# A change to a kernel

A Trainium2 kernel in raw Bass. Each change is traced through the code before it is run; then its result is given, and at the end why.

## The inputs

From the reference program:

~~~python
D_MODEL = 1024
BATCH = 1
SEQ = 256
DEPTH = 2
N_MIXERS = 3
N_ATTN_LAYERS = len(range(0, DEPTH, N_MIXERS))
N_CONV_LAYERS = len(range(1, DEPTH, N_MIXERS))
N_SGU_LAYERS = len(range(2, DEPTH, N_MIXERS))
ATTN_HEADS = 8
ATTN_HEAD_DIM = D_MODEL // (2 * ATTN_HEADS)
Q_BLOCK = 128
REL_BUCKETS = 32
REL_MAX_DIST = 128
CONV_WIDTH = 3
SGU_CHUNK = 128
SGU_GROUPS = 8
SGU_GROUP_DIM = D_MODEL // SGU_GROUPS
PEER_HEADS = 8
PEER_NKEYS = 128
PEER_EXPERTS = PEER_NKEYS * PEER_NKEYS
PEER_KEY_DIM = 256
PEER_HALF = PEER_KEY_DIM // 2
PEER_TOPK = 16
PEER_TOKEN_BLOCK = 128
EPS = 1e-6
kernel_name = "hybrid_diffattn_shortconv_gmlp_peer"
F32 = jnp.float32
_drawn_inputs = setup_inputs
def setup_inputs(seed: int = 0) -> dict:
    key = jax.random.key(seed)
    ks = iter(jax.random.split(key, 32))
    D = D_MODEL
    NA, NC, NS = N_ATTN_LAYERS, N_CONV_LAYERS, N_SGU_LAYERS
    DH = ATTN_HEAD_DIM
    def nrm(shape, scale):
        return jax.random.normal(next(ks), shape, F32) * scale
    return {
        "x": nrm((BATCH, SEQ, D), 1.0),
        "rel_bias": nrm((REL_BUCKETS, ATTN_HEADS), 0.5),
        "norm_mix": 1.0 + nrm((DEPTH, D), 0.02),
        "norm_ffn": 1.0 + nrm((DEPTH, D), 0.02),
        "attn_w_qkv": nrm((NA, D, 3 * D), D ** -0.5),
        "attn_q_gain": 1.0 + nrm((NA, DH), 0.02),
        "attn_k_gain": 1.0 + nrm((NA, DH), 0.02),
        "attn_lam_q1": nrm((NA, DH), 0.1),
        "attn_lam_k1": nrm((NA, DH), 0.1),
        "attn_lam_q2": nrm((NA, DH), 0.1),
        "attn_lam_k2": nrm((NA, DH), 0.1),
        "attn_sub_gain": 1.0 + nrm((NA, 2 * DH), 0.02),
        "attn_w_o": nrm((NA, D, D), D ** -0.5),
        "conv_w_in": nrm((NC, D, 3 * D), D ** -0.5),
        "conv_w": nrm((NC, CONV_WIDTH, D), CONV_WIDTH ** -0.5),
        "conv_w_out": nrm((NC, D, D), D ** -0.5),
        "sgu_w_in": nrm((NS, D, 2 * D), D ** -0.5),
        "sgu_v_gain": 1.0 + nrm((NS, D), 0.02),
        "sgu_w_s": nrm((NS, SGU_GROUPS, SGU_CHUNK, SGU_CHUNK), SGU_CHUNK ** -0.5),
        "sgu_b_s": 1.0 + nrm((NS, SGU_GROUPS, SGU_CHUNK), 0.02),
        "sgu_w_out": nrm((NS, D, D), D ** -0.5),
        "peer_w_q": nrm((DEPTH, D, PEER_HEADS * PEER_KEY_DIM), D ** -0.5),
        "peer_keys": nrm((DEPTH, PEER_HEADS, 2, PEER_NKEYS, PEER_HALF), PEER_HALF ** -0.5),
        "peer_u": nrm((DEPTH, PEER_EXPERTS, D), D ** -0.5),
        "peer_v": nrm((DEPTH, PEER_EXPERTS, D), 0.25),
    }
def setup_inputs(seed=0):
    import zlib
    import numpy as np
    out = dict(_drawn_inputs(seed))
    spreads = {}
    factors = {'attn_lam_q2': 2.799, 'attn_lam_k2': 5.201, 'attn_lam_k1': 2.87}
    for name, (base, spread) in spreads.items():
        noise = np.random.default_rng([zlib.crc32(name.encode()), seed]).standard_normal(out[name].shape)
        drawn = base * np.exp(spread * noise) if base else spread * noise
        out[name] = __import__('jax').numpy.asarray(drawn.astype(out[name].dtype))
    for name, factor in factors.items():
        out[name] = (out[name] * factor).astype(out[name].dtype)
    return out
~~~

## The kernel

This version passes the check below. Parts that the changes do not touch are left out, as marked.

~~~python
import math
from contextlib import ExitStack
import numpy as np
import concourse.bass as bass
from concourse import mybir
F32 = mybir.dt.float32
U32 = mybir.dt.uint32
I32 = mybir.dt.int32
ALU = mybir.AluOpType
ACT = mybir.ActivationFunctionType
AX = mybir.AxisListType
P = 128
D = 1024
SEQ = 256
DEPTH = 2
KT = D // P
HEADS = 8
DH = 64
BUCKETS = 32
MAX_DIST = 128
PH = 8
TOPK = 16
NKEYS = 128
EXPERTS = NKEYS * NKEYS
# ... lines 25 to 30 stand in the diff
EPS = 1e-6
LAM_INIT = 0.8 - 0.6 * math.exp(-0.3 * 0)
FAR = 383
GELU_C = math.sqrt(2.0 / math.pi)
LOW = -3.0e38
# ... lines 36 to 46 left out
def stage_uses(n):
    layer, block = divmod(n, 2)
    pp = [f"in{c}" for c in range(6)]
    tt = ["x0", "x1"]
    ss = []
    if n == 0:
        tt += [f"spread{c}" for c in range(4)]
    if layer == 0:
        tt += ["q0", "q1", "k0", "k1"]
        for c in range(2):
            ss += [f"logits{pair}{m}" for pair in (2 * c, 2 * c + 1) for m in range(2)]
            tt += [f"attn{c}{kb}" for kb in range(block + 1)]
            pp += [f"pv{c}"]
        tt += ["y0", "y1"]
# ... lines 61 to 79 stand in the diff
        self.number = {key: i for i, key in enumerate(order)}
    def bank(self, *key):
        return self.banks[self.number[key] % 2]
    def read_sem(self, *key):
        return self.read[self.number[key] % 2]
    def written_sem(self, *key):
        return self.written[self.number[key] % 2]
    def times(self, *key):
        return self.number[key] // 2
def build(nc, x, rel_bias, norm_mix, norm_ffn, w_qkv, q_gain, k_gain, lam_q1, lam_k1, lam_q2, lam_k2,
          sub_gain, w_o, conv_w_in, conv_w, conv_w_out, peer_w_q, peer_keys, peer_u, peer_v, one_hot, out):
    with ExitStack() as ctx:
        def sb(name, shape, dt=F32):
            return ctx.enter_context(nc.sbuf_tensor(name, shape, dt))
        def psum(name):
            return ctx.enter_context(nc.psum_tensor(name, [P, 512], F32))
        def sem(name):
            return ctx.enter_context(nc.semaphore(name))
        bias_dram = nc.dram_tensor("bias_by_distance", (HEADS, FAR + 1), F32, kind="Internal").ap()
        h = sb("h", [P, 2, D])
        xn = sb("xn", [P, D])
        xf = sb("xf", [P, 2, D])
        xT = sb("xT", [P, KT, P])
        yT = sb("yT", [P, KT, P])
        gain_mix = sb("gain_mix", [P, D])
        gain_ffn = sb("gain_ffn", [P, D])
        ident = sb("ident", [P, P])
        reverse = sb("reverse", [P, P])
        wring = sb("wring", [P, 2, KT * CHUNK])
        rows = sb("rows", [P, 3 * D])
        kT = sb("kT", [P, HEADS * SEQ + 16])
        vrows = sb("vrows", [P, 2, D])
        qTa = sb("qTa", [P, HEADS, P])
        bias = sb("bias", [P, HEADS, SEQ])
        ex = sb("ex", [P, 8, SEQ])
        attn = sb("attn", [P, 4, SEQ])
        aT = sb("aT", [P, 2, 4, P])
        scratch = sb("scratch", [P, 2 * D])
        qT = sb("qT", [P, 4, P])
        keysT = sb("keysT", [P, 2 * PH, NKEYS])
        score = sb("score", [P, 4, NKEYS])
        cand = sb("cand", [P, 2, TOPK, TOPK])
        pick = sb("pick", [P, 2, TOPK * TOPK])
        top = sb("top", [P, 2 * PH, TOPK])
# ... lines 124 to 131 stand in the diff
        row_f = sb("row_f", [P, 2, 2 * TOPK])
        idx_f = sb("idx_f", [P, 2 * TOPK])
        idx = sb("idx", [P, WINDOWS * SLOTS], U32)
        idx_now = sb("idx_now", [P, 2, 4 * GROUP], U32)
        gates = sb("gates", [P, WINDOWS * SLOTS])
# ... lines 137 to 139 left out
        root = sb("root", [P, 32])
        root_t = sb("root_t", [P, 32])
        mx = sb("mx", [P, 8])
        sums = sb("sums", [P, 8])
# ... lines 144 to 147 left out
        subg = sb("subg", [P, P])
# ... lines 149 to 170 left out
        pp, tt, ss = pools["pp"], pools["tt"], pools["ss"]
        loads = [(n, *what) for n in range(WINDOWS) for what in stage_loads(n)]
        load_no = {key: i for i, key in enumerate(loads)}
        x_in = [sem("x_in0"), sem("x_in1")]
        gains_in = [sem("gains_in0"), sem("gains_in1")]
# ... lines 176 to 178 left out
        w_in = [sem("w_in0"), sem("w_in1")]
        ident_made = sem("ident_made")
        consts_made = sem("consts_made")
        xn_ready = sem("xn_ready")
        qk_ready = sem("qk_ready")
        logit_max = sem("logit_max")
        exps = sem("exps")
        attn_ready = sem("attn_ready")
        y_ready = sem("y_ready")
        yT_ready = sem("yT_ready")
        z_ready = sem("z_ready")
        score_used = sem("score_used")
        idx_ready = sem("idx_ready")
        best_ready = sem("best_ready")
        best_exp = sem("best_exp")
# ... lines 194 to 215 left out
        zT = kT[:, 0:KT * (SEQ + 2)].rearrange("p (c t) -> p c t", c=KT)
        kTh = kT[:, 0:HEADS * SEQ].rearrange("p (h t) -> p h t", h=HEADS)
# ... lines 218 to 223 left out
        def copied(eng, pool, *keys):
            for key in keys:
                eng.wait_ge(pool.read_sem(*key), pool.times(*key) + 1)
        def written(eng, pool, *key):
            eng.wait_ge(pool.written_sem(*key), pool.times(*key) + 1)
        block = ctx.enter_context(nc.Block())
# ... lines 230 to 258 left out
        def _(pool):
# ... lines 260 to 278 left out
            def quarter_windows(pair, first):
                for q in range(2):
                    pool.wait_ge(idx_ready, 2 * pair + (q + 1))
                    if not first:
                        for r in range(RING):
                            pool.wait_ge(v_in[r], 16 * 16 * pair + 128 * (q - 2) + 128)
                    nc.gpsimd.tensor_copy(idx_now[:, q, :], idx[:, bass.ds(64 * pair + 32 * q, 32)]).then_inc(idx_copied, 1)
                    pool.wait_ge(idx_copied, 2 * pair + (q + 1))
# ... lines 287 to 296 left out
            for j in range(GROUP):
                last = WINDOWS * SLOTS - GROUP + j
                gather(v_dram, ring_v, v_used, v_in, last, False, 64 - GROUP + j)
        @block.tensor
        def _(pe):
            def take(pool, *key):
                if pool.times(*key):
                    pe.wait_ge(pool.read_sem(*key), pool.times(*key))
                return pool.bank(*key)
            def project(n, what, c, src):
                i = load_no[(n, what, c)]
                pe.wait_ge(w_in[i % 2], 16 * (i // 2 + 1))
                use = f"{what}{c}"
                bank = take(pp, n, use)
                for k in range(KT):
                    mm = nc.tensor.matmul(bank[:, :], src[:, k, :], wslot(i)[:, k, :], start=(k == 0), stop=(k == KT - 1))
                mm.then_inc(pp.written_sem(n, use), 1)
            def transpose4(n, use, tiles):
                bank = take(tt, n, use)
# ... lines 316 to 416 stand in the diff
                tt.written_sem("start", "convw"), 1)
# ... lines 418 to 438 stand in the diff
                    src = pool.bank(n, use)[:, :]
# ... lines 440 to 493 stand in the diff
                nc.scalar.activation(gelu_e[:, :], gelu_b[:, :], ACT.Exp, scale=-2.0 * GELU_C).then_inc(gelu_exp, 1)
                act.wait_ge(weight_ready, s + 1)
                for j in range(GROUP):
                    if not (isinstance(s, int) and s == 0):
                        act.wait_ge(v_used, s * GROUP + (j + 1 - GROUP))
                    nc.scalar.activation(diag[:, j, :], ident[:, :], ACT.Copy, scale=weight[:, j:j + 1]).then_inc(diag_ready, 1)
            act.dma_start(h[:, 1, :], x_dram[1]).then_inc(x_in[1], 16)
            act.dma_start(gain_ffn[:, :], norm_ffn[0:1, :].partition_broadcast(P)).then_inc(gains_in[0], 16)
# ... lines 502 to 509 left out
            for dst, src in small:
                act.dma_start(dst, src).then_inc(small_in, 16)
            act.wait_ge(lam_sum, 2)
            nc.scalar.activation(lam_s[:, :], lam_s[:, :], ACT.Exp).then_inc(lam_exp, 1)
            act.wait_ge(consts_made, 4)
            act.dma_start(bias_dram, bias_rows[:, :]).then_inc(bias_out, 16)
# ... lines 516 to 532 stand in the diff
            done = [0]
            def link(ins):
                done[0] += 1
                ins.then_inc(dve_step, 1)
                dve.wait_ge(dve_step, done[0])
            def rms(src3, count, dim):
                sq = scratch[:, 0:count * dim].rearrange("p (c d) -> p c d", d=dim)
                link(nc.vector.tensor_tensor(sq, src3, src3, ALU.mult))
                link(nc.vector.tensor_reduce(stat[:, 0:count], sq, AX.X, ALU.add))
                link(nc.vector.tensor_scalar(stat[:, 0:count], stat[:, 0:count], 1.0 / dim, EPS, ALU.mult, ALU.add))
                v, y, t = stat[:, 0:count], root[:, 0:count], root_t[:, 0:count]
                link(nc.vector.tensor_scalar(y.bitcast(U32), v.bitcast(U32), 1, None, ALU.logical_shift_right))
                link(nc.vector.tensor_scalar(y.bitcast(U32), y.bitcast(U32), -1.0, float(0x5F3759DF), ALU.mult, ALU.add))
                for _ in range(3):
                    link(nc.vector.tensor_tensor(t, y, y, ALU.mult))
                    link(nc.vector.tensor_tensor(t, t, v, ALU.mult))
                    link(nc.vector.tensor_scalar(t, t, -0.5, 1.5, ALU.mult, ALU.add))
                    link(nc.vector.tensor_tensor(y, y, t, ALU.mult))
            def norm(b, gain, dst):
# ... lines 552 to 554 left out
                dve.sem_inc(xn_ready, 1)
            def finish(window):
                b = window % 2
                dve.wait_ge(v_used, SLOTS * (window + 1))
                for half in range(2):
                    hh = h[:, b, half * 512:(half + 1) * 512]
                    link(nc.vector.tensor_tensor(hh, hh, acc[half][:, :], ALU.add))
# ... lines 562 to 591 stand in the diff
                a = scratch[:, 0:D].rearrange("p (c t) -> p c t", c=KT)
                t = scratch[:, D:2 * D].rearrange("p (c t) -> p c t", c=KT)
                for w in range(3):
                    tap = cw[:, w * KT:(w + 1) * KT].unsqueeze(2).to_broadcast([P, KT, P])
                    link(nc.vector.tensor_tensor(a if w == 0 else t, zT[:, :, b * P + w:b * P + w + P], tap, ALU.mult))
                    if w:
# ... lines 598 to 626 stand in the diff
                    link(nc.vector.tensor_tensor(cand[:, j, :, :], s0, s1, ALU.add))
                flat = [cand[:, j, :, :].rearrange("p a c -> p (a c)") for j in range(2)]
                top16(flat, [best[:, 2 * c + j, :] for j in range(2)], [pos[:, j * TOPK:(j + 1) * TOPK] for j in range(2)])
# ... lines 630 to 640 left out
                    link(nc.vector.tensor_reduce(row_f[:, side_no, :], one, AX.X, ALU.add))
                link(nc.vector.tensor_scalar(idx_f[:, :], row_f[:, 0, :], float(NKEYS), float(layer * EXPERTS), ALU.mult, ALU.add))
                link(nc.vector.tensor_tensor(idx_f[:, :], idx_f[:, :], row_f[:, 1, :], ALU.add))
# ... lines 644 to 696 stand in the diff
                        hh = h[:, b, c * CHUNK:(c + 1) * CHUNK]
# ... lines 698 to 714 stand in the diff
                dve.wait_ge(gelu_step, s * 5 + 1)
                nc.vector.scalar_tensor_tensor(out=gelu_b[:, :], in0=gelu_a[:, :], scalar=1.0, in1=dots[:, :],
                                               op0=ALU.add, op1=ALU.mult).then_inc(gelu_arg, 1)
                nc.vector.tensor_tensor(dots_g[:, :], dots[:, :], gates[:, bass.ds(s * GROUP, GROUP)], ALU.mult).then_inc(gelu_step, 1)
                dve.wait_ge(gelu_exp, s + 1)
                nc.vector.tensor_scalar(gelu_e[:, :], gelu_e[:, :], 1.0, None, ALU.add).then_inc(gelu_step, 1)
# ... lines 721 to 723 left out
                if not fresh:
                    dve.wait_ge(diag_ready, s * GROUP)
                nc.vector.tensor_tensor(weight[:, :], gelu_e[:, :], dots_g[:, :], ALU.mult).then_inc(gelu_step, 1)
                dve.wait_ge(gelu_step, s * 5 + 5)
                dve.sem_inc(weight_ready, 1)
# ... lines 729 to 732 left out
            dve.sem_inc(consts_made, 1)
            link(nc.vector.tensor_scalar(qg[:, 0:1], qg[:, 0:1], DH ** -0.5, None, ALU.mult))
            dve.sem_inc(consts_made, 1)
            link(nc.vector.tensor_scalar(subg[:, :], subg[:, :], 1.0 - LAM_INIT, None, ALU.mult))
            for i in range(2):
                pair = lam4[:, 2 * i, :]
                link(nc.vector.tensor_tensor(pair, pair, lam4[:, 2 * i + 1, :], ALU.mult))
                link(nc.vector.tensor_reduce(lam_s[:, i:i + 1], pair, AX.X, ALU.add))
                dve.sem_inc(lam_sum, 1)
# ... lines 742 to 746 left out
            dve.sem_inc(tt.read_sem("start", "convw"), 1)
            written(dve, tt, "start", "bias")
# ... lines 749 to 765 stand in the diff
        'peer_keys', 'peer_u', 'peer_v']
def kernel(**inputs):
# ... lines 768 to 780 left out
~~~

## The check

Each version is built for the chip and then run in the instruction-level simulator with its race detector on. The run must end, and the outputs must be finite and agree with the reference within bounds. A version can fail by a data race, a semaphore race, a deadlock, NaN or inf, wrong values, a read of memory that it has not written, or a refusal by the build. The simulator fills memory that was never written with NaN and refuses most reads of bytes that still belong to an earlier tile. The race detector takes semaphore waits and drains, with what follows from them, as order. Queue order serves between TensorE's matmuls and transposes, except in the row-tile case below; on another engine it does not order a compute instruction's write after an earlier compute instruction's read, whatever the distance. It also counts as data races, when nothing orders them, two engines on one PSUM bank and 32-partition quadrant, reads included; two matmuls from different row tiles of one tiling mode into one bank and quadrant; and two Pool instructions in which different Q7 cores both read or both write the same 16 partitions, the cores being counted from each operand's start partition. A wait on an engine's compute instruction covers its earlier compute instructions. Most reads of SBUF or PSUM bytes last written under another tensor's name are refused, padding included.

## Change 1, to the kernel above

~~~diff
--- before.py
+++ after.py
@@ -25,6 +25,8 @@
 SLOTS = PH * TOPK
 GROUP = 8
 GROUPS = SLOTS // GROUP
+TICKS = 2 * GROUPS
+LATE = 6
 RING = 4
 WINDOWS = DEPTH * (SEQ // P)
 CHUNK = 512
@@ -61,19 +63,16 @@
     else:
         tt += ["z0", "z1", "g0", "g1"]
     pp += ["out0", "out1"]
-    tt += ["f0", "f1"]
     if block == 0:
         tt += [f"keys{c}" for c in range(4)]
-    for c in range(4):
-        pp += [f"wq{c}"]
-        tt += [f"qt{c}"]
-        ss += [f"score{c}"]
+    tt += ["f0", "f1"]
+    pp += [f"wq{c}" for c in range(4)]
+    tt += [f"qt{c}" for c in range(4)]
+    ss += [f"score{c}" for c in range(4)]
     return pp, tt, ss
 def stage_loads(n):
-    loads = [("in", c) for c in range(6)] + [("out", c) for c in range(2)]
-    if n % 2 == 0:
-        loads += [("keys", 0)]
-    return loads + [("wq", c) for c in range(4)]
+    keys = [("keys", 0)] if n % 2 == 0 else []
+    return [("in", c) for c in range(6)] + keys + [(what, c) for what, cs in (("out", 2), ("wq", 4)) for c in range(cs)]
 class Pool:
     def __init__(self, banks, written, read, order):
         self.banks, self.written, self.read = banks, written, read
@@ -124,8 +123,8 @@
         top_i = sb("top_i", [P, 2 * PH, TOPK], U32)
         top_f = sb("top_f", [P, 2 * PH, TOPK])
         best = sb("best", [P, PH, TOPK])
-        best_e = sb("best_e", [P, PH, TOPK])
-        best_s = sb("best_s", [P, PH])
+        best_e = sb("best_e", [P, 2, TOPK])
+        best_s = sb("best_s", [P, 2])
         pos = sb("pos", [P, 2 * TOPK], U32)
         pos2 = sb("pos2", [P, 2, 2 * TOPK], U32)
         pos_f = sb("pos_f", [P, 2, 2 * TOPK])
@@ -316,101 +315,117 @@
                 for j, tile in enumerate(tiles):
                     t = nc.tensor.transpose(bank[:, j * P:(j + 1) * P], tile, ident[:, :])
                 t.then_inc(tt.written_sem(n, use), 1)
-            def side(n, g):
+            def tiles(src, first):
+                return [src[:, (first + j) * P:(first + j + 1) * P] for j in range(4)]
+            def logits(n, pair):
+                nk = (n + 1) * P
+                for m in range(2):
+                    use = f"logits{pair}{m}"
+                    bank = take(ss, n, use)
+                    for i in range(2):
+                        mm = nc.tensor.matmul(bank[:, i * SEQ:i * SEQ + nk], qTa[m * DH:(m + 1) * DH, 2 * pair + i, :],
+                                              kTh[m * DH:(m + 1) * DH, 2 * pair + i, 0:nk], start=True, stop=True)
+                    mm.then_inc(ss.written_sem(n, use), 1)
+            def turn_attention(n, c):
+                pe.wait_ge(attn_ready, 2 * n + c + 1)
+                for kb in range(n + 1):
+                    transpose4(n, f"attn{c}{kb}", [attn[:, i, kb * P:(kb + 1) * P] for i in range(4)])
+            def mix_values(n, c):
+                copied(pe, tt, *((n, f"attn{c}{kb}") for kb in range(n + 1)))
+                copied(pe, pp, *((m, f"in{k}") for m in range(n + 1) for k in (4, 5)))
+                bank = take(pp, n, f"pv{c}")
+                for i in range(4):
+                    head = 4 * c + i
+                    for kb in range(n + 1):
+                        mm = nc.tensor.matmul(bank[:, i * P:(i + 1) * P], aT[:, kb, i, :],
+                                              vrows[:, kb, head * P:(head + 1) * P], start=(kb == 0), stop=(kb == n))
+                mm.then_inc(pp.written_sem(n, f"pv{c}"), 1)
+            def side(n, q):
                 layer, b = divmod(n, 2)
-                if g == 1:
+                if q == 2:
                     pe.wait_ge(xn_ready, 2 * n + 1)
                     for c in range(2):
-                        transpose4(n, f"x{c}", [xn[:, (4 * c + j) * P:(4 * c + j + 1) * P] for j in range(4)])
-                if g == 3 and n == 0:
+                        transpose4(n, f"x{c}", tiles(xn, 4 * c))
+                if 2 <= q <= 7:
+                    if q == 2:
+                        copied(pe, tt, (n, "x0"), (n, "x1"))
+                    project(n, "in", q - 2, xT)
+                if q == 5 and n == 0:
                     pe.wait_ge(bias_in, 16)
                     pe.wait_ge(ident_made, 2)
                     for c in range(4):
                         bank = take(tt, n, f"spread{c}")
                         nc.tensor.matmul(bank[:, :], reverse[:, :], ex[:, 2 * c:2 * c + 2, :].rearrange("p h k -> p (h k)"),
                                          start=True, stop=True).then_inc(tt.written_sem(n, f"spread{c}"), 1)
-                chunks = {1: [0], 2: [1, 2], 3: [3, 4], 4: [5]}
-                for c in chunks.get(g, []):
-                    copied(pe, tt, (n, "x0"), (n, "x1"))
-                    project(n, "in", c, xT)
-                if g == 4 and layer == 0:
+                if q == 8 and layer == 0:
                     pe.wait_ge(qk_ready, n + 1)
-                    for part, at in (("q", 0), ("k", D)):
+                    for part, first in (("q", 0), ("k", KT)):
                         for c in range(2):
-                            transpose4(n, f"{part}{c}", [rows[:, at + (4 * c + j) * P:at + (4 * c + j + 1) * P] for j in range(4)])
-                if g == 4 and layer == 1:
+                            transpose4(n, f"{part}{c}", tiles(rows, first + 4 * c))
+                if q == 9 and layer == 1:
                     pe.wait_ge(z_ready, b + 1)
-                    for part, at in (("z", D), ("g", 0)):
+                    for part, first in (("z", KT), ("g", 0)):
                         for c in range(2):
-                            transpose4(n, f"{part}{c}", [rows[:, at + (4 * c + j) * P:at + (4 * c + j + 1) * P] for j in range(4)])
-                if g in (5, 6) and layer == 0:
-                    c = g - 5
-                    nk = (b + 1) * P
-                    copied(pe, tt, *((n, f"{part}{k}") for part in "qk" for k in range(2)))
-                    for pair in (2 * c, 2 * c + 1):
-                        for m in range(2):
-                            use = f"logits{pair}{m}"
-                            bank = take(ss, n, use)
-                            for i in range(2):
-                                mm = nc.tensor.matmul(bank[:, i * SEQ:i * SEQ + nk], qTa[m * DH:(m + 1) * DH, 2 * pair + i, :],
-                                                      kTh[m * DH:(m + 1) * DH, 2 * pair + i, 0:nk], start=True, stop=True)
-                            mm.then_inc(ss.written_sem(n, use), 1)
-                    pe.wait_ge(attn_ready, 2 * n + c + 1)
-                    for kb in range(b + 1):
-                        transpose4(n, f"attn{c}{kb}", [attn[:, i, kb * P:(kb + 1) * P] for i in range(4)])
-                    copied(pe, tt, *((n, f"attn{c}{kb}") for kb in range(b + 1)))
-                    copied(pe, pp, (n, "in4"), (n, "in5"))
-                    bank = take(pp, n, f"pv{c}")
-                    for i in range(4):
-                        head = 4 * c + i
-                        for kb in range(b + 1):
-                            mm = nc.tensor.matmul(bank[:, i * P:(i + 1) * P], aT[:, kb, i, :],
-                                                  vrows[:, kb, head * P:(head + 1) * P], start=(kb == 0), stop=(kb == b))
-                    mm.then_inc(pp.written_sem(n, f"pv{c}"), 1)
-                if g == 7:
+                            transpose4(n, f"{part}{c}", tiles(rows, first + 4 * c))
+                if layer == 0:
+                    if q in (9, 10, 12, 13):
+                        if q == 9:
+                            copied(pe, tt, *((n, f"{part}{k}") for part in "qk" for k in range(2)))
+                        logits(n, {9: 0, 10: 1, 12: 2, 13: 3}[q])
+                    if q in (13, 16):
+                        turn_attention(n, (q - 13) // 3)
+                    if q in (14, 17):
+                        mix_values(n, (q - 14) // 3)
+                if q == 19 and layer == 0:
+                    pe.wait_ge(y_ready, n + 1)
+                    for c in range(2):
+                        transpose4(n, f"y{c}", tiles(rows, 4 * c))
+                out_at = 19 if layer == 0 else 12
+                if q == out_at:
                     if layer == 0:
-                        pe.wait_ge(y_ready, n + 1)
-                        for c in range(2):
-                            transpose4(n, f"y{c}", [rows[:, (4 * c + j) * P:(4 * c + j + 1) * P] for j in range(4)])
                         copied(pe, tt, (n, "y0"), (n, "y1"))
                     else:
                         pe.wait_ge(yT_ready, b + 1)
-                    for c in range(2):
-                        project(n, "out", c, yT)
-                if g == 9:
+                    project(n, "out", 0, yT)
+                if q == out_at + 1:
+                    project(n, "out", 1, yT)
+                if q == 11 - layer and b == 0:
+                    i = load_no[(n, "keys", 0)]
+                    pe.wait_ge(w_in[i % 2], 16 * (i // 2 + 1))
+                    for c in range(4):
+                        transpose4(n, f"keys{c}", tiles(wring[:, i % 2, :], 4 * c))
+                if q == 22:
                     pe.wait_ge(xn_ready, 2 * n + 2)
                     for c in range(2):
-                        transpose4(n, f"f{c}", [xf[:, b, (4 * c + j) * P:(4 * c + j + 1) * P] for j in range(4)])
-                    if b == 0:
-                        i = load_no[(n, "keys", 0)]
-                        pe.wait_ge(w_in[i % 2], 16 * (i // 2 + 1))
-                        for c in range(4):
-                            transpose4(n, f"keys{c}", [wring[:, i % 2, (4 * c + j) * P:(4 * c + j + 1) * P] for j in range(4)])
-                if 9 <= g <= 12:
-                    c = g - 9
+                        transpose4(n, f"f{c}", tiles(xf[:, b, :], 4 * c))
                     copied(pe, tt, (n, "f0"), (n, "f1"))
-                    project(n, "wq", c, xT)
+                    project(n, "wq", 0, xT)
+                turn_at = {23: 0, 24: 1, 26: 2, 28: 3}
+                if q in turn_at:
+                    c = turn_at[q]
                     copied(pe, pp, (n, f"wq{c}"))
-                    transpose4(n, f"qt{c}", [rows[:, (4 * c + j) * P:(4 * c + j + 1) * P] for j in range(4)])
+                    transpose4(n, f"qt{c}", tiles(rows, 4 * c))
+                    if c < 3:
+                        project(n, "wq", c + 1, xT)
                     copied(pe, tt, (n, f"qt{c}"), (2 * layer, f"keys{c}"))
                     bank = take(ss, n, f"score{c}")
                     for j in range(4):
                         mm = nc.tensor.matmul(bank[:, j * P:(j + 1) * P], qT[:, j, :], keysT[:, 4 * c + j, :], start=True, stop=True)
                     mm.then_inc(ss.written_sem(n, f"score{c}"), 1)
-            def add_experts(group, first, last):
-                for j in range(GROUP):
+            def add_experts(group, slots, first, last):
+                for j in slots:
                     pe.wait_ge(v_in[j % RING], group * 32 + 16 * (j // RING + 1))
                     pe.wait_ge(diag_ready, group * GROUP + (j + 1))
                     for half in range(2):
                         mm = nc.tensor.matmul(acc[half][:, :], diag[:, j, :], ring_v[:, j % RING, half * 512:(half + 1) * 512],
                                               start=(first and j == 0), stop=(last and j == GROUP - 1))
                     mm.then_inc(v_used, 1)
-            def step(s):
+            def step(s, half):
                 if s > 0:
                     g = s - 1
-                    if g % GROUPS == 0 and g:
+                    if g % GROUPS == 0 and g and half == 0:
                         pe.wait_ge(acc_read, g // GROUPS)
-                    add_experts(g, g % GROUPS == 0, g % GROUPS == GROUPS - 1)
+                    add_experts(g, HALVES[half], g % GROUPS == 0, g % GROUPS == GROUPS - 1)
             pe.wait_ge(ident_made, 1)
             pe.wait_ge(small_in, SMALL * 16)
             nc.tensor.transpose(tt.bank("start", "convw")[:, 0:24], cw_rows[:, :], ident[0:24, 0:24]).then_inc(
@@ -418,21 +433,18 @@
             pe.wait_ge(dve_step, 1)
             nc.tensor.matmul(tt.bank("start", "bias")[0:HEADS, 0:FAR + 1], rel[:, :], hot[:, :], start=True, stop=True).then_inc(
                 tt.written_sem("start", "bias"), 1)
-            for g in range(GROUPS):
-                side(0, g)
-            for n in range(WINDOWS - 1):
-                for g in range(GROUPS):
-                    step(n * GROUPS + g)
-                    side(n + 1, g)
-            last = (WINDOWS - 1) * GROUPS
-            step(last)
-            step(last + 1)
-            with nc.tensor.Fori(last + 1, last + GROUPS - 1) as group:
-                add_experts(group, False, False)
-            step(last + GROUPS)
+            for q in range(TICKS - LATE):
+                side(0, q)
+            for tick in range((WINDOWS - 1) * TICKS + LATE):
+                step(tick // 2, tick % 2)
+                side(*divmod(tick + TICKS - LATE, TICKS))
+            alone = ((WINDOWS - 1) * TICKS + LATE) // 2
+            with nc.tensor.Fori(alone - 1, WINDOWS * GROUPS - 1) as group:
+                add_experts(group, range(GROUP), False, False)
+            add_experts(WINDOWS * GROUPS - 1, range(GROUP), False, True)
         @block.scalar
         def _(act):
-            def side(n, g):
+            def side(n, q):
                 layer, b = divmod(n, 2)
                 def copy(pool, use, dst, scale=1.0):
                     written(act, pool, n, use)
@@ -440,54 +452,63 @@
                     if len(dst.shape) == 3:
                         src = src.rearrange("p (a c) -> p a c", a=4)
                     nc.scalar.activation(dst, src, ACT.Copy, scale=scale).then_inc(pool.read_sem(n, use), 1)
-                if g == 1:
+                if q == 2:
                     for c in range(2):
                         copy(tt, f"x{c}", xT[:, 4 * c:4 * c + 4, :])
-                chunks = {1: [0], 2: [1, 2], 3: [3, 4], 4: [5]}
-                for c in chunks.get(g, []):
+                if 2 <= q <= 7:
+                    c = q - 2
                     if layer == 0 and c >= 4:
                         copy(pp, f"in{c}", vrows[:, b, (c - 4) * CHUNK:(c - 3) * CHUNK])
                     else:
                         copy(pp, f"in{c}", rows[:, c * CHUNK:(c + 1) * CHUNK])
-                if g == 4 and layer == 0:
+                if q == 8 and layer == 0:
                     act.wait_ge(consts_made, 3)
                     for c in range(2):
                         copy(tt, f"q{c}", qTa[:, 4 * c:4 * c + 4, :], qg[:, 0:1])
                     for c in range(2):
                         copy(tt, f"k{c}", kTh[:, 4 * c:4 * c + 4, b * P:(b + 1) * P], qg[:, 1:2])
-                if g == 4 and layer == 1:
+                if q == 9 and layer == 1:
                     for c in range(2):
                         copy(tt, f"z{c}", zT[:, 4 * c:4 * c + 4, 2 + b * P:2 + (b + 1) * P])
                     for c in range(2):
                         copy(tt, f"g{c}", qTa[:, 4 * c:4 * c + 4, :])
-                if g in (5, 6) and layer == 0:
-                    c = g - 5
-                    nk = (b + 1) * P
-                    act.wait_ge(logit_max, 2 * n + c + 1)
-                    for i in range(8):
-                        nc.scalar.activation(ex[:, i, 0:nk], ex[:, i, 0:nk], ACT.Exp, bias=mx[:, i:i + 1],
-                                             accum_out=sums[:, i:i + 1]).then_inc(exps, 1)
-                    for kb in range(b + 1):
-                        copy(tt, f"attn{c}{kb}", aT[:, kb, :, :])
-                    copy(pp, f"pv{c}", rows[:, c * CHUNK:(c + 1) * CHUNK])
-                if g == 7 and layer == 0:
-                    for c in range(2):
-                        copy(tt, f"y{c}", yT[:, 4 * c:4 * c + 4, :])
-                if g == 9:
+                if layer == 0:
+                    if q in (11, 14):
+                        c = (q - 11) // 3
+                        nk = (b + 1) * P
+                        act.wait_ge(logit_max, 2 * n + c + 1)
+                        for i in range(8):
+                            nc.scalar.activation(ex[:, i, 0:nk], ex[:, i, 0:nk], ACT.Exp, bias=mx[:, i:i + 1],
+                                                 accum_out=sums[:, i:i + 1]).then_inc(exps, 1)
+                    if q in (13, 16):
+                        c = (q - 13) // 3
+                        for kb in range(b + 1):
+                            copy(tt, f"attn{c}{kb}", aT[:, kb, :, :])
+                    if q in (14, 17):
+                        c = (q - 14) // 3
+                        copy(pp, f"pv{c}", rows[:, c * CHUNK:(c + 1) * CHUNK])
+                    if q == 19:
+                        for c in range(2):
+                            copy(tt, f"y{c}", yT[:, 4 * c:4 * c + 4, :])
+                if q == 11 - layer and b == 0:
+                    for c in range(4):
+                        copy(tt, f"keys{c}", keysT[:, 4 * c:4 * c + 4, :])
+                if q == 22:
                     for c in range(2):
                         copy(tt, f"f{c}", xT[:, 4 * c:4 * c + 4, :])
-                    if b == 0:
-                        for c in range(4):
-                            copy(tt, f"keys{c}", keysT[:, 4 * c:4 * c + 4, :])
-                if 9 <= g <= 12:
-                    c = g - 9
-                    copy(pp, f"wq{c}", rows[:, c * CHUNK:(c + 1) * CHUNK])
+                    copy(pp, "wq0", rows[:, 0:CHUNK])
+                turn_at = {23: 0, 24: 1, 26: 2, 28: 3}
+                if q in turn_at:
+                    c = turn_at[q]
                     copy(tt, f"qt{c}", qT[:, :, :])
+                    if c < 3:
+                        copy(pp, f"wq{c + 1}", rows[:, (c + 1) * CHUNK:(c + 2) * CHUNK])
                     if 4 * n + c:
                         act.wait_ge(score_used, 4 * n + c)
                     copy(ss, f"score{c}", score[:, :, :])
-                if g == 13:
-                    act.wait_ge(best_ready, n + 1)
+                if q in (25, 27, 29, 31):
+                    c = (q - 25) // 2
+                    act.wait_ge(best_ready, 4 * n + c + 1)
                     nc.scalar.activation(best_e[:, :, :], best_e[:, :, :], ACT.Exp).then_inc(best_exp, 1)
             def step(s):
                 act.wait_ge(gelu_arg, s + 1)
@@ -516,17 +537,19 @@
             act.wait_ge(bias_out, 16)
             spread = bass.AP(tensor=bias_dram.tensor, offset=0, ap=[[1, P], [FAR + 1, HEADS], [1, SEQ]])
             act.dma_start(ex[:, :, :], spread).then_inc(bias_in, 16)
-            for g in range(GROUPS):
-                side(0, g)
-            for n in range(WINDOWS - 1):
-                for g in range(GROUPS):
-                    step(n * GROUPS + g)
-                    side(n + 1, g)
-                    if n == 1 and g == 0:
-                        act.wait_ge(xn_ready, 4)
-                        act.dma_start(gain_mix[:, :], norm_mix[1:2, :].partition_broadcast(P)).then_inc(gains_in[1], 16)
-                        act.dma_start(gain_ffn[:, :], norm_ffn[1:2, :].partition_broadcast(P)).then_inc(gains_in[1], 16)
-            with nc.scalar.Fori((WINDOWS - 1) * GROUPS, WINDOWS * GROUPS) as s:
+            for q in range(TICKS - LATE):
+                side(0, q)
+            for tick in range((WINDOWS - 1) * TICKS + LATE):
+                if tick % 2:
+                    step(tick // 2)
+                n, q = divmod(tick + TICKS - LATE, TICKS)
+                side(n, q)
+                if n == 2 and q == 0:
+                    act.wait_ge(xn_ready, 4)
+                    act.dma_start(gain_mix[:, :], norm_mix[1:2, :].partition_broadcast(P)).then_inc(gains_in[1], 16)
+                    act.dma_start(gain_ffn[:, :], norm_ffn[1:2, :].partition_broadcast(P)).then_inc(gains_in[1], 16)
+            alone = ((WINDOWS - 1) * TICKS + LATE) // 2
+            with nc.scalar.Fori(alone, WINDOWS * GROUPS) as s:
                 step(s)
         @block.vector
         def _(dve):
@@ -562,30 +585,34 @@
                 dve.sem_inc(acc_read, 1)
                 if window >= WINDOWS - 2:
                     dve.sem_inc(h_done, 1)
-            def attention(n, c):
-                b = n
-                nk = (b + 1) * P
+            def add_bias(n, pair):
+                nk = (n + 1) * P
                 first_key = SEQ - nk
-                for k in range(4):
-                    pair, m = 2 * c + k // 2, k % 2
+                for m in range(2):
                     key = (n, f"logits{pair}{m}")
                     written(dve, ss, *key)
                     src = ss.bank(*key)[:, :].rearrange("p (i k) -> p i k", i=2)[:, :, 0:nk]
-                    at = 4 * (k // 2) + m
+                    at = 4 * (pair % 2) + m
                     link(nc.vector.tensor_tensor(ex[:, at:at + 3:2, 0:nk], src,
                                                  bias[:, 2 * pair:2 * pair + 2, first_key:first_key + nk], ALU.add))
                     dve.sem_inc(ss.read_sem(*key), 1)
-                link(nc.vector.tensor_reduce(mx[:, :], ex[:, :, 0:nk], AX.X, ALU.max))
+            def negative_max(n):
+                link(nc.vector.tensor_reduce(mx[:, :], ex[:, :, 0:(n + 1) * P], AX.X, ALU.max))
                 link(nc.vector.tensor_scalar(mx[:, :], mx[:, :], -1.0, None, ALU.mult))
                 dve.sem_inc(logit_max, 1)
+            def difference(n, c):
+                nk = (n + 1) * P
                 dve.wait_ge(exps, 8 * (2 * n + c + 1))
                 link(nc.vector.reciprocal(sums[:, :], sums[:, :]))
                 second = sums[:, :].rearrange("p (i m) -> p i m", m=2)[:, :, 1]
                 link(nc.vector.tensor_scalar(second, second, neg_lam[:, 0:1], None, ALU.mult))
                 for i in range(4):
-                    link(nc.vector.tensor_scalar(ex[:, 2 * i + 1, 0:nk], ex[:, 2 * i + 1, 0:nk], sums[:, 2 * i + 1:2 * i + 2], None, ALU.mult))
-                    link(nc.vector.scalar_tensor_tensor(out=attn[:, i, 0:nk], in0=ex[:, 2 * i, 0:nk], scalar=sums[:, 2 * i:2 * i + 1],
-                                                        in1=ex[:, 2 * i + 1, 0:nk], op0=ALU.mult, op1=ALU.add))
+                    last = nc.vector.tensor_scalar(ex[:, 2 * i + 1, 0:nk], ex[:, 2 * i + 1, 0:nk], sums[:, 2 * i + 1:2 * i + 2], None, ALU.mult)
+                link(last)
+                for i in range(4):
+                    last = nc.vector.scalar_tensor_tensor(out=attn[:, i, 0:nk], in0=ex[:, 2 * i, 0:nk], scalar=sums[:, 2 * i:2 * i + 1],
+                                                          in1=ex[:, 2 * i + 1, 0:nk], op0=ALU.mult, op1=ALU.add)
+                link(last)
                 dve.sem_inc(attn_ready, 1)
             def convolve(b):
                 copied(dve, tt, *((2 + b, f"{part}{k}") for part in "zg" for k in range(2)))
@@ -598,29 +625,30 @@
                         link(nc.vector.tensor_tensor(a, a, t, ALU.add))
                 link(nc.vector.tensor_tensor(yT[:, :, :], a, qTa[:, :, :], ALU.mult))
                 dve.sem_inc(yT_ready, 1)
-            def route(n, c):
-                layer = n // 2
+            def top16(values, tops, indices):
+                for v, t in zip(values, tops):
+                    last = nc.vector.max(t[:, 0:8], v)
+                link(last)
+                for v, t, i in zip(values, tops, indices):
+                    last = nc.vector.max_index(i[:, 0:8], t[:, 0:8], v)
+                link(last)
+                for v, t in zip(values, tops):
+                    last = nc.vector.match_replace(v, t[:, 0:8], v, LOW)
+                link(last)
+                for v, t in zip(values, tops):
+                    last = nc.vector.max(t[:, 8:16], v)
+                link(last)
+                for v, t, i in zip(values, tops, indices):
+                    last = nc.vector.max_index(i[:, 8:16], t[:, 8:16], v)
+                link(last)
+            def best_keys(n, c):
                 copied(dve, ss, (n, f"score{c}"))
                 hp = range(4 * c, 4 * c + 4)
-                def top16(values, tops, indices):
-                    for v, t in zip(values, tops):
-                        last = nc.vector.max(t[:, 0:8], v)
-                    link(last)
-                    for v, t, i in zip(values, tops, indices):
-                        last = nc.vector.max_index(i[:, 0:8], t[:, 0:8], v)
-                    link(last)
-                    for v, t in zip(values, tops):
-                        last = nc.vector.match_replace(v, t[:, 0:8], v, LOW)
-                    link(last)
-                    for v, t in zip(values, tops):
-                        last = nc.vector.max(t[:, 8:16], v)
-                    link(last)
-                    for v, t, i in zip(values, tops, indices):
-                        last = nc.vector.max_index(i[:, 8:16], t[:, 8:16], v)
-                    link(last)
                 top16([score[:, j, :] for j in range(4)], [top[:, k, :] for k in hp], [top_i[:, k, :] for k in hp])
                 dve.sem_inc(score_used, 1)
                 link(nc.vector.tensor_copy(top_f[:, 4 * c:4 * c + 4, :], top_i[:, 4 * c:4 * c + 4, :]))
+            def best_pairs(n, c):
+                layer = n // 2
                 for j in range(2):
                     s0 = top[:, 4 * c + 2 * j, :].unsqueeze(2).to_broadcast([P, TOPK, TOPK])
                     s1 = top[:, 4 * c + 2 * j + 1, :].unsqueeze(1).to_broadcast([P, TOPK, TOPK])
@@ -644,53 +672,59 @@
                 at = n * SLOTS + c * 2 * TOPK
                 link(nc.vector.tensor_copy(idx[:, at:at + 2 * TOPK], idx_f[:, :]))
                 dve.sem_inc(idx_ready, 1)
-            def gate(n):
-                link(nc.vector.tensor_tensor(best_e[:, :, :], best[:, :, :], best[:, :, 0:1].to_broadcast([P, PH, TOPK]), ALU.subtract))
+            def gate(n, c):
+                pair = best[:, 2 * c:2 * c + 2, :]
+                link(nc.vector.tensor_tensor(best_e[:, :, :], pair, pair[:, :, 0:1].to_broadcast([P, 2, TOPK]), ALU.subtract))
                 dve.sem_inc(best_ready, 1)
-                dve.wait_ge(best_exp, n + 1)
+                dve.wait_ge(best_exp, 4 * n + c + 1)
                 link(nc.vector.tensor_reduce(best_s[:, :], best_e[:, :, :], AX.X, ALU.add))
                 link(nc.vector.reciprocal(best_s[:, :], best_s[:, :]))
-                g3 = gates[:, n * SLOTS:(n + 1) * SLOTS].rearrange("p (h k) -> p h k", h=PH)
-                link(nc.vector.tensor_tensor(g3, best_e[:, :, :], best_s[:, :].unsqueeze(2).to_broadcast([P, PH, TOPK]), ALU.mult))
-            def side(n, g):
+                at = n * SLOTS + c * 2 * TOPK
+                g3 = gates[:, at:at + 2 * TOPK].rearrange("p (h k) -> p h k", h=2)
+                link(nc.vector.tensor_tensor(g3, best_e[:, :, :], best_s[:, :].unsqueeze(2).to_broadcast([P, 2, TOPK]), ALU.mult))
+            def side(n, q):
                 layer, b = divmod(n, 2)
-                if g == 0:
-                    if layer:
-                        finish(n - 2)
+                if q == 1:
                     if layer == 0:
                         dve.wait_ge(x_in[b], 16)
                     dve.wait_ge(gains_in[layer], 32)
                     norm(b, gain_mix, xn[:, :])
-                if n == 0 and g == 3:
-                    for k in range(4):
-                        key = (n, f"spread{k}")
+                if q == 5 and n == 0:
+                    for c in range(4):
+                        key = (n, f"spread{c}")
                         written(dve, tt, *key)
-                        link(nc.vector.tensor_copy(bias[:, 2 * k:2 * k + 2, :].rearrange("p h k -> p (h k)"), tt.bank(*key)[:, :]))
+                        link(nc.vector.tensor_copy(bias[:, 2 * c:2 * c + 2, :].rearrange("p h k -> p (h k)"), tt.bank(*key)[:, :]))
                         dve.sem_inc(tt.read_sem(*key), 1)
-                if g == 4 and layer == 0:
-                    copied(dve, pp, *((n, f"in{c}") for c in range(4)))
-                    qk = rows[:, 0:2 * D].rearrange("p (c d) -> p c d", d=DH)
-                    rms(qk, 32, DH)
-                    link(nc.vector.tensor_tensor(qk, qk, root[:, 0:32].unsqueeze(2).to_broadcast([P, 32, DH]), ALU.mult))
-                    dve.sem_inc(qk_ready, 1)
-                if g == 4 and layer == 1:
-                    if b == 0:
-                        link(nc.vector.memset(zT[:, :, 0:2], 0.0))
-                    copied(dve, pp, *((n, f"in{c}") for c in range(2, 6)))
-                    link(nc.vector.tensor_tensor(rows[:, D:2 * D], rows[:, D:2 * D], rows[:, 2 * D:3 * D], ALU.mult))
-                    dve.sem_inc(z_ready, 1)
-                if g in (5, 6) and layer == 0:
-                    attention(n, g - 5)
-                if g == 5 and layer == 1:
-                    convolve(b)
-                if g == 7 and layer == 0:
-                    copied(dve, pp, (n, "pv0"), (n, "pv1"))
-                    o3 = rows[:, 0:D].rearrange("p (h d) -> p h d", h=HEADS)
-                    rms(o3, HEADS, P)
-                    link(nc.vector.tensor_tensor(o3, o3, root[:, 0:HEADS].unsqueeze(2).to_broadcast([P, HEADS, P]), ALU.mult))
-                    link(nc.vector.tensor_tensor(o3, o3, subg[:, :].unsqueeze(1).to_broadcast([P, HEADS, P]), ALU.mult))
-                    dve.sem_inc(y_ready, 1)
-                if g == 8:
+                if layer == 0:
+                    if q == 6:
+                        copied(dve, pp, *((n, f"in{c}") for c in range(4)))
+                        qk = rows[:, 0:2 * D].rearrange("p (c d) -> p c d", d=DH)
+                        rms(qk, 32, DH)
+                        link(nc.vector.tensor_tensor(qk, qk, root[:, 0:32].unsqueeze(2).to_broadcast([P, 32, DH]), ALU.mult))
+                        dve.sem_inc(qk_ready, 1)
+                    if q in (10, 11, 13, 14):
+                        add_bias(n, {10: 0, 11: 1, 13: 2, 14: 3}[q])
+                    if q in (11, 14):
+                        negative_max(n)
+                    if q in (12, 15):
+                        difference(n, (q - 12) // 3)
+                    if q == 18:
+                        copied(dve, pp, (n, "pv0"), (n, "pv1"))
+                        o3 = rows[:, 0:D].rearrange("p (h d) -> p h d", h=HEADS)
+                        rms(o3, HEADS, P)
+                        link(nc.vector.tensor_tensor(o3, o3, root[:, 0:HEADS].unsqueeze(2).to_broadcast([P, HEADS, P]), ALU.mult))
+                        link(nc.vector.tensor_tensor(o3, o3, subg[:, :].unsqueeze(1).to_broadcast([P, HEADS, P]), ALU.mult))
+                        dve.sem_inc(y_ready, 1)
+                else:
+                    if q == 8:
+                        if b == 0:
+                            link(nc.vector.memset(zT[:, :, 0:2], 0.0))
+                        copied(dve, pp, *((n, f"in{c}") for c in range(2, 6)))
+                        link(nc.vector.tensor_tensor(rows[:, D:2 * D], rows[:, D:2 * D], rows[:, 2 * D:3 * D], ALU.mult))
+                        dve.sem_inc(z_ready, 1)
+                    if q == 10:
+                        convolve(b)
+                if q == (21 if layer == 0 else 14):
                     for c in range(2):
                         key = (n, f"out{c}")
                         written(dve, pp, *key)
@@ -698,17 +732,21 @@
                         link(nc.vector.tensor_tensor(hh, hh, pp.bank(*key)[:, :], ALU.add))
                         dve.sem_inc(pp.read_sem(*key), 1)
                     norm(b, gain_ffn, xf[:, b, :])
-                if 9 <= g <= 12:
-                    route(n, g - 9)
-                if g == 13:
-                    gate(n)
-            def step(s, b):
-                fresh = isinstance(s, int) and s == 0
-                for j in range(GROUP):
+                if 24 <= q <= 31:
+                    c = (q - 24) // 2
+                    if q % 2 == 0:
+                        best_keys(n, c)
+                    else:
+                        best_pairs(n, c)
+                        gate(n, c)
+            def dot(s, b, slots):
+                for j in slots:
                     dve.wait_ge(u_in[j % RING], s * 32 + 16 * (j // RING + 1))
                     row = ring_u[:, j % RING, :]
                     nc.vector.tensor_tensor_reduce(row, row, xf[:, b, :], 1.0, 0.0, ALU.mult, ALU.add,
                                                    dots[:, j:j + 1]).then_inc(dot_done, 1)
+            def weigh(s):
+                fresh = isinstance(s, int) and s == 0
                 dve.wait_ge(dot_done, s * GROUP + GROUP)
                 nc.vector.scalar_tensor_tensor(out=gelu_a[:, :], in0=dots[:, :], scalar=0.044715, in1=dots[:, :],
                                                op0=ALU.mult, op1=ALU.mult).then_inc(gelu_step, 1)
@@ -749,17 +787,22 @@
             link(nc.vector.tensor_copy(bias_rows[:, :], tt.bank("start", "bias")[0:HEADS, 0:FAR + 1]))
             dve.sem_inc(tt.read_sem("start", "bias"), 1)
             dve.sem_inc(consts_made, 1)
-            for g in range(GROUPS):
-                side(0, g)
-            for n in range(WINDOWS - 1):
-                for g in range(GROUPS):
-                    step(n * GROUPS + g, n % 2)
-                    side(n + 1, g)
-            step((WINDOWS - 1) * GROUPS, 1)
-            finish(WINDOWS - 2)
-            with nc.vector.Fori((WINDOWS - 1) * GROUPS + 1, WINDOWS * GROUPS) as s:
-                step(s, 1)
+            for q in range(TICKS - LATE):
+                side(0, q)
+            for tick in range((WINDOWS - 1) * TICKS + LATE):
+                s, half = divmod(tick, 2)
+                dot(s, (s // GROUPS) % 2, HALVES[half])
+                if half:
+                    weigh(s)
+                if tick % TICKS == 1 and s:
+                    finish(s // GROUPS - 1)
+                side(*divmod(tick + TICKS - LATE, TICKS))
+            alone = ((WINDOWS - 1) * TICKS + LATE) // 2
+            with nc.vector.Fori(alone, WINDOWS * GROUPS) as s:
+                dot(s, 1, range(GROUP))
+                weigh(s)
             finish(WINDOWS - 1)
+HALVES = (range(0, GROUP // 2), range(GROUP // 2, GROUP))
 SMALL = 12
 _INS = ['x', 'rel_bias', 'norm_mix', 'norm_ffn', 'attn_w_qkv', 'attn_q_gain', 'attn_k_gain', 'attn_lam_q1', 'attn_lam_k1',
         'attn_lam_q2', 'attn_lam_k2', 'attn_sub_gain', 'attn_w_o', 'conv_w_in', 'conv_w', 'conv_w_out', 'peer_w_q',
~~~

### Trace

1. Hunks in order.
- Constants: TICKS = 2*GROUPS = 32, LATE = 6.
- `stage_uses`: `f0, f1` move behind `keys0..3` in the tt list, and wq, qt and score become plain runs. `stage_loads`: keys goes between in and out.
- SBUF: `best_e` becomes [P,2,16], `best_s` becomes [P,2].
- PE: `side` is re-cut into 32 ticks. keys transposes move to `q == 11 - layer`, attention is split into logits, turn and mix. `step` gains halves and the tail Fori is re-ranged.
- ACT: the same re-cut, with best_exp now once per c, and the gain DMA at n=2, q=0.
- DVE: attention is split, `top16` is hoisted, `gate` runs per c, `step` is split into `dot` and `weigh`, `finish` moves, and the tail loop is re-ranged.
- `HALVES` is added at module level.

2. Loop counts. GROUPS = 16. The three engines run `side(0, q)` for q = 0..25, then ticks 0..101 with `divmod(tick + 26, 32)`: tick 0 gives (0,26), tick 6 gives (1,0), tick 38 gives (2,0), tick 101 gives (3,31). All windows are covered. PE ticks reach s = 50, which adds group 49; `alone` = 102//2 = 51, `Fori(50, 63)` adds 50..62, then 63 is added. ACT and DVE run 51..63. Counts agree.

3. Does `finish` come before the later reader of h? `tick % TICKS == 1 and s` fires at ticks 33, 65, 97, giving finish(0), (1), (2). norm of n=2 runs at q=1, tick 39, and norm of n=3 at tick 71. PE's `pe.wait_ge(acc_read, g // GROUPS)` for g=16 is in step(17, 0), tick 34, after finish(0) can be met. finish(0) needs v_used 128, which PE reaches in step(16, 1) at tick 33 with no wait on acc_read before it. That order holds.

4. xf reuse: n=2 writes `xf[:, 0]` at q=14, tick 52, and window 0's dots end at tick 31. n=3 writes `xf[:, 1]` at tick 84, and window 1's dots end at tick 63. The DVE passed `dve.wait_ge(dot_done, s * GROUP + GROUP)` in between, so this is ordered.

5. Gates: c=0 of window 0 is written at q=25, before tick 0; c=1 at q=27, tick 1, and first used by group 4 at tick 9. best_ready and best_exp both count 4n+c+1 on both sides. The [P,2,16] slices `best[:, 2*c:2*c+2, :]` match best_e. ACT waits at q = 25, 27, 29, 31, the same ticks as DVE's `gate`. The counts pair up.

6. Gain DMA: ACT waits xn_ready 4 at tick 38. DVE makes the fourth norm at n=1, q=21, tick 27. It is satisfiable, and the norm that waits on gains_in[1] is at tick 39.

7. Weight order. `stage_loads(0)`: in0..5 = 0..5, keys = 6, out0, out1 = 7, 8, wq = 9..12. PE uses in at q=2..7, keys at q=11, out at q=19 and 20, wq at q=22 onward. That matches. For n=2 it is keys at q=10, out at q=12, which also matches. The lines of the loading queue are left out.

8. pp order: the list is in0..5, pv0, pv1, out0, out1, wq0..3. PE takes in at q=2..7, pv at 14 and 17, out at 19 and 20, wq at 22, 23, 24, 26. Same order. ss: logits 0..3 at q = 9, 10, 12, 13, then scores. Same order.

9. tt order for n=0: is the numbering still the order of use? The list from `stage_uses(0)` is x0, x1, spread0..3, q0, q1, k0, k1, attn00, attn10, y0, y1, then `if block == 0: tt += [f"keys{c}" for c in range(4)]`, then f0, f1, qt. PE's order by tick is x (q=2), spread (q=5), q/k (q=8), keys (`if q == 11 - layer and b == 0`, so q=11), attn0 (`q in (13, 16)`), attn1 (q=16), y (q=19), f (q=22). So keys0..3 are numbered behind attn and y but are taken before them.

10. What does that do at `take`? It runs `pe.wait_ge(pool.read_sem(*key), pool.times(*key))`, with times = number // 2, the count of earlier uses of that bank. Taking the two "start" uses as 0 and 1 (their listing is among the lines left out): x0, x1 = 2, 3, spread = 4..7, q0..k1 = 8..11, attn00 = 12, attn10 = 13, y0 = 14, y1 = 15, keys0 = 16. keys0 is in bank 0 with times 8. Reads completed on bank 0 when PE stands at q=11: number 0, x0, spread0, spread2, q0, k0, which is 6. The missing two are attn00 and y0. A different offset of the start uses changes the parity only: the four uses attn00, attn10, y0, y1 put two on each bank, so two reads are short either way.

11. Can another engine supply those reads? attn00's read is ACT's `copy(tt, "attn00", ...)` at q=13, which needs PE's transposes at q=13, behind the blocked `take` in PE's own stream. ACT itself, at q=11, finishes the eight Exps and then enters `copy(tt, "keys0", ...)`, whose written wait is for count 9 on bank 0; PE has made 6. ACT stops there. DVE completes `difference(0, 0)` at q=12, then `add_bias` at q=13 waits for logits20, which PE issues at q=12. All three stand still for ever, and Pool waits on idx_ready 1, which DVE gives only at q=25.

12. Layer 1 for comparison: z and g at q=9, keys at q=10, f at q=22; the list reads x, z, g, keys, f. Consistent, so the mismatch is in window 0 only, but window 0 is first.

13. Could a race be met before that point? In q=0..11 DVE's ex writes in `add_bias` follow PE's logits, hence PE's earlier spread matmuls that read ex. In `difference`, `link(last)` after four tensor_scalars covers the earlier ones, and attn is fresh. `logit_max` precedes the Exps, and `exps` 8 precedes the scaling. logits pair 1 take waits for DVE's reads of pair 0. No unordered pair appears among the printed lines.

14. Weighing. The blocking `take` of keys0 at q=11 of window 0 holds on every schedule, and nothing printed before it fails. New operands are plain slices of known shapes, so a refusal at the build is unlikely. The remaining doubt is the hidden construction of the pools, which would have to reorder the uses to avoid this. The forecast is a deadlock, with PE waiting for tt reads that its own later transposes must precede.

Verdict before the run: it deadlocks (chance of passing: 4 in 100).

### Result

The version deadlocked.

~~~text
DeadlockException: Deadlock detected!
simulate(): machine quiescent with 54 timeline(s) still parked — deadlock:
  core 0 I-1628: parked on SemWait { wait: SyncWait { sync_type: semaphore, id: 106, ant_name: Some("tt_read0"), wait_mode: sem_ge_imm, wait_value: Some(8), wait_reg: None }, receive_overhead_ns: 29 }
  core 0 I-1648: parked on Device
~~~

## Trying a fix

Step 9 found the fault: the message's wait on tt_read0 for 8 is step 10's take of keys0 at q=11 in window 0. A repair must number keys0..3 before the attention uses there; delaying the transposes instead would undo the intended schedule.

~~~diff
--- before.py
+++ after.py
@@ -56,4 +56,6 @@
     if layer == 0:
         tt += ["q0", "q1", "k0", "k1"]
+        if block == 0:
+            tt += [f"keys{c}" for c in range(4)]
         for c in range(2):
             ss += [f"logits{pair}{m}" for pair in (2 * c, 2 * c + 1) for m in range(2)]
@@ -64,5 +66,5 @@
         tt += ["z0", "z1", "g0", "g1"]
     pp += ["out0", "out1"]
-    if block == 0:
+    if layer == 1 and block == 0:
         tt += [f"keys{c}" for c in range(4)]
     tt += ["f0", "f1"]
~~~

Window 0 then lists x, spread, q, k, keys, attn, y, f, qt, which is the order in which PE takes them; window 2 keeps its matching order. Each take counts only reads that ACT or DVE can already supply, and keys are listed once per layer. The number of uses stays the same, so later parities hold. The remaining risk is a fault after q=11 that the deadlock hid, likely in the left-out weight loader or the Pool loop. Chance of passing: 88 in 100.

The patched version passed the check.

The run confirms that listing keys before the attention uses in window 0 lets every engine finish, with outputs within bounds; the patched version was not run on a chip. The patch cures the fault and adds no wait. It gives up none of the change's schedule: the keys transposes stay at ticks 11 and 10. The two hunks were tested only together. The forecast's remark on the weight loader and the Pool loop was a guess at left-out lines.

## Why change 1 failed

`take` makes PE wait on `pool.read_sem(*key)` for `number // 2`, so for each bank the order in which `stage_uses` lists its uses must be the order in which PE takes them. This rule comes from the code. Before the change the two agreed: the keys transposes stood at `g == 9`, behind attn, y and f, and the list had them there too.

A chip would hang as well: the code's wait can never be satisfied, and the Trainium skill's page "Debugging Trainium Hangs" names unsatisfiable semaphore waits as a cause.

The trace in hindsight. Steps 9 to 11 decided it, and they hold. Step 10 assumed that "start" takes numbers 0 and 1, from left-out lines; the printed message agrees with that. Step 7 left the loading queue open, and step 14 left the hidden pool construction open. The result shows that the construction does not reorder the uses in a way that avoids the deadlock. The patched version, which differs from the failing one only in the list order, clears the loading order as far as the check goes. The trace named no second fault, and the run showed none.

To carry over. When a change moves a use of rotating PSUM banks to another point of an engine's stream, and its waits are computed from a separately written list, compare that list with the new issue order for each window, bank by bank. For the first moved use, count the reads that can finish before it.
